# A change to a kernel

A Trainium2 kernel in raw Bass. Each change is traced through the code before it is run; then its result is given, and at the end why.

## The inputs

From the reference program:

~~~python
D_MODEL = 1024
BATCH = 1
SEQ = 1024
DEPTH = 2
GRID_W = 64
CTX_LEN = 256
N_EVEN = (DEPTH + 1) // 2
N_ODD = DEPTH // 2
EPS = 1e-6
CHUNK = 128
A_WIDTH = D_MODEL // 2
A_GROUPS = 4
A_GROUP_W = A_WIDTH // A_GROUPS
B_WIDTH = D_MODEL // 2
B_CH = 16
B_GROUPS = B_WIDTH // B_CH
B_STATE = 64
EVEN_IN = 3 * A_WIDTH + 2 * B_WIDTH
EVEN_MIX = A_WIDTH + B_WIDTH
HEAD_DIM = 128
N_Q = D_MODEL // HEAD_DIM
N_KV = 2
Q_PER_KV = N_Q // N_KV
C_WIDTH = N_Q * HEAD_DIM
KV_WIDTH = N_KV * HEAD_DIM
ODD_IN = 2 * C_WIDTH + 2 * KV_WIDTH
Q_BLOCK = 128
ROPE_THETA = 10000.0
ROPE_PAIRS = HEAD_DIM // 4
kernel_name = "hybrid_gmlp_s5_gqa_prefix_trunk"
~~~

The reference program's inputs, by name, type and shape:

~~~text
x: float32 [1, 1024, 1024]
c: float32 [1, 1024]
ctx: float32 [1, 256, 1024]
c_ctx: float32 [1024]
norm_g: float32 [2, 1024]
w_mod: float32 [2, 1024, 3072]
b_mod: float32 [2, 3072]
we_in: float32 [1, 1024, 2560]
we_out: float32 [1, 1024, 1024]
gm_v_g: float32 [1, 512]
gm_w_s: float32 [1, 4, 128, 128]
gm_b_s: float32 [1, 4, 128]
s5_lam_re: float32 [1, 2, 32, 64]
s5_lam_im: float32 [1, 2, 32, 64]
s5_log_dt: float32 [1, 2, 32]
s5_b_re: float32 [1, 2, 32, 64, 16]
s5_b_im: float32 [1, 2, 32, 64, 16]
s5_c_re: float32 [1, 2, 32, 16, 64]
s5_c_im: float32 [1, 2, 32, 16, 64]
s5_d: float32 [1, 512]
s5_w_glu: float32 [1, 512, 512]
s5_b_glu: float32 [1, 512]
wo_in: float32 [1, 1024, 2560]
wo_out: float32 [1, 1024, 1024]
q_norm_g: float32 [1, 128]
k_norm_g: float32 [1, 128]
final_g: float32 [1024]
~~~

## The kernel

This version passes the check below. Parts that the changes do not touch are left out, as marked.

~~~python
import math
from contextlib import ExitStack
import numpy as np
from concourse import mybir
F32 = mybir.dt.float32
F32R = mybir.dt.float32r
I32 = mybir.dt.int32
ACT = mybir.ActivationFunctionType
ALU = mybir.AluOpType
AX = mybir.AxisListType
P = 128
D = 1024
KT = D // P
NCTX, SEQ = 256, 1024
TOK = NCTX + SEQ
CT, LT = NCTX // P, SEQ // P
TT = CT + LT
EPS = 1e-6
# ... lines 19 to 21 left out
G = 32
HC = 16
NS = 64
NCH = TOK // CH
# ... lines 26 to 32 left out
QC = 256
# ... lines 34 to 40 stand in the diff
        def sb(name, n, dt=F32):
            return es.enter_context(nc.sbuf_tensor(name, [P, n], dt))
        def sem(name):
            return es.enter_context(nc.semaphore(name))
# ... lines 45 to 51 left out
        def region(name, n, *layouts):
            got = []
            for i, parts in enumerate(layouts):
                with ExitStack() as own:
                    at = 0
                    for part, offset, words in parts:
                        if offset > at:
                            own.enter_context(nc.sbuf_tensor(f"{name}_skip{i}_{at}", [P, offset - at], F32))
                        got.append(own.enter_context(nc.sbuf_tensor(part, [P, words], F32R))[:, :])
                        at = offset + words
            return [sb(name, n)] + got
        RA, a_hi, ot_hi_a, p_lo, p_hi = region("region_a", 10240, [("a_hi", 0, 10240)],
                                               [("ot_hi_a", 0, 5120), ("p_lo", 5120, 2560), ("p_hi", 7680, 2560)])
        RB, b_lo, ones_r, nm, KTh, KTl, Vl = region(
            "region_b", 10240, [("b_lo", 0, 10240)], [("ones_r", 1152, P), ("neg_max", 1280, 1024), ("k_t_hi", 5120, 2560), ("k_t_lo", 7680, 2560)],
            [("v_lo", 2560, 2560)])
        RC, c_lo, Vh, ot_hi_c = region("region_c", 10240, [("c_lo", 0, 10240)], [("v_hi", 0, 2560), ("ot_hi_c", 6144, 3072)])
        RD, OTl, qTh, qTl = region("region_d", (NCH + 1) * 2 * G, [("ot_lo", 0, 8192), ("q_t_hi", 8192, 1024), ("q_t_lo", 9216, 1024)])
# ... lines 70 to 74 left out
        small = sb("small", 336)
        L8 = sb("lam8", P)
        rt = sb("rec_tmp", P)
        mrow = sb("mod_row", P)
        ps = es.enter_context(nc.psum_tensor("ps", [P, 8, 512], F32))
# ... lines 80 to 94 left out
        modc = [sm(48).rearrange("p (b c) -> p b c", c=2) for _ in range(2)]
        hA = [sm(16).rearrange("p (k c) -> p k c", c=2) for _ in range(2)]
        ssq, msq, rstd = sm(10), sm(10), sm(10)
        smax = sm(8).rearrange("p (i h) -> p i h", i=2)
        rinv = sm(HPK)
        epsc, onec = sm(1), sm(1)
# ... lines 101 to 107 stand in the diff
        hT0 = RB[:, :].rearrange("p (k t) -> p k t", t=TOK)
# ... lines 109 to 140 left out
        OTh = [(ot_hi_a[:, D * t:D * t + D] if t < 5 else ot_hi_c[:, D * (t - 5):D * (t - 4)]).rearrange("p (h q) -> p h q", q=P)
# ... lines 142 to 147 stand in the diff
        xstg = [ring[:, 2 * SLOT + 1280 * i:2 * SLOT + 1280 * i + 1280].rearrange("p (s n) -> p s n", n=NCH) for i in (0, 1, 2, 0)]
        BB = RD[:, 1024:2048].rearrange("p (r g h) -> p r g h", r=2, h=HC)
        Cx = RD[:, 2048:3072].rearrange("p (r g h) -> p r g h", r=2, h=HC)
# ... lines 151 to 173 left out
        (dt, xe, kf, rr, ex, mg, s_, c_, r2, odd, sg, sn, cn, lr, li, fr, fi, t1, t2, t3, den, msk, t4, th) = s5t
        even, sin_sign, cos_sign = ex, msk, t4
        param_ops = []
        ki, kj = shc(G).bitcast(I32), shc(G).bitcast(I32)
# ... lines 178 to 186 left out
        fgb = shared[:, 1024:2048]
        qjunk = shared[:, 2304:2560]
# ... lines 189 to 210 stand in the diff
            sem("cop_out"), sem("k_mm"), sem("k_ev"), sem("kt_out"), sem("mod_tr"))
        s_h_hi, s_xs_mm, s_xs_ev, s_h_lod, s_ws_tr, s_ws_ev = (
            sem("h_hi"), sem("xs_mm"), sem("xs_ev"), sem("h_lod"), sem("ws_tr"), sem("ws_ev"))
# ... lines 214 to 238 left out
        s_u_in, s_u_in3, s_gb_in, s_y_in, s_y_in3, s_k_dd, s_ga_half, s_pchain, s_trig = (
            sem("u_in"), sem("u_in3"), sem("gb_in"), sem("y_in"), sem("y_in3"), sem("k_dd"), sem("ga_half"), sem("pchain"), sem("trig"))
        ld_x = [sem(f"ld_x{i}") for i in range(5)]
        w_in = [sem(f"w_in{i}") for i in range(NSLOT)]
# ... lines 243 to 249 stand in the diff
        splits = front + [("out0", q) for q in range(4)] + [("kv", q) for q in range(2)]
# ... lines 251 to 255 left out
        before = {u: ([None] + [w for w in uses[:i] if place[w][0] == place[u][0]])[-1] for i, u in enumerate(uses)}
# ... lines 257 to 274 left out
        def slot_raw(u):
            return slot(u)[:, 0:SLOT // 2].rearrange("p (k n) -> p k n", n=QC)
# ... lines 277 to 288 stand in the diff
        def f_bank(j):
# ... lines 290 to 303 left out
        def _(sp):
# ... lines 305 to 332 left out
            def token_loads(dst, name):
                sp.dma_start(dst[:, 0:CT, :], ctx_in[0].rearrange("(t p) f -> p t f", p=P)).then_inc(name[0], 16)
                for t in range(0, LT, 2):
# ... lines 336 to 350 stand in the diff
            sp.wait_ge(s_par_ok, 1)
            sp.dma_start(wsraw, gm_w_s[0].rearrange("g p q -> p g q")).then_inc(s_ld_ws, 16)
# ... lines 353 to 422 left out
            for i in range(2 * LT):
                if i >= 2:
                    sp.wait_ge(s_a_gr, i - 1)
                sp.dma_start(gbuf[:, i % 2], gate_d[i // 2, i % 2].rearrange("p h q -> p (h q)")).then_inc(s_gate_in[i % 2], 16)
# ... lines 427 to 433 stand in the diff
# ... lines 434 to 440 left out
        def _(pool):
            g = nc.gpsimd
            n = [0]
            def step(ins):
                n[0] += 1
                ins.then_inc(s_pchain, 1)
                pool.wait_ge(s_pchain, n[0])
            def tt(o, a, b, op):
                step(g.tensor_tensor(o, a, b, op))
            def ts(o, a, s1, op1, s2=None, op2=ALU.bypass):
# ... lines 451 to 456 stand in the diff
                tt(c_, c_, r2, ALU.mult)
# ... lines 458 to 502 left out
            def weights_rest(u):
                pool.wait_ge(s_w_hi, splits.index(u) + 1)
                wh, wl = slot_parts(u)
                g.tensor_tensor(wl, slot_raw(u), wh.bitcast(F32), ALU.subtract).then_inc(s_w_lo, 1)
# ... lines 507 to 548 left out
        def _(act):
            a = nc.scalar
            def copy(o, i):
                return a.activation(o, i, ACT.Copy)
            act.dma_start(ident[:], ident_in).then_inc(s_ld_const, 16)
# ... lines 554 to 562 stand in the diff
                a.activation(junk, Xt, ACT.Square, accum_out=ssq[:, t:t + 1]).then_inc(done, 1)
            def weights_round(u):
                act.wait_ge(w_in[place[u][0]], 16 * (place[u][1] + 1))
                copy(slot_parts(u)[0], slot_raw(u)).then_inc(s_w_hi, 1)
            def mod_row(m):
                act.wait_ge(s_mod_mm, m + 1)
                if m:
                    act.wait_ge(s_mod_tr, m)
                copy(mrow[:], ps[:, 6, 0:P]).then_inc(s_mod_row, 1)
# ... lines 572 to 591 left out
            def between_tiles(work):
                for kind, i in work:
# ... lines 594 to 606 left out
                    if kind == "vg":
                        act.wait_ge(s_vn_ok, 1)
                        for t in range(i, i + 5):
# ... lines 610 to 657 stand in the diff
                between_tiles(after_v.get(t, ()))
# ... lines 659 to 750 left out
            for j in range(12):
                act.wait_ge(s_glu_mm, j + 1)
                nt = NCH * SCH[j % 3][1]
                a.activation(ps[:, j % 4, 0:nt], ps[:, j % 4, 0:nt], ACT.Sigmoid,
                             bias=bglu[:, j // 3:j // 3 + 1]).then_inc(s_glu_sg, 1)
# ... lines 756 to 758 left out
# ... lines 759 to 765 stand in the diff
                    a.activation(xn[t], x1[:, t], ACT.Copy, scale=rstd[:, t:t + 1]).then_inc(s_xna, 1)
            for q, (t0, nt) in enumerate(CHUNKS):
                for t in range(t0 // P, (t0 + nt) // P):
# ... lines 769 to 773 left out
# ... lines 774 to 780 stand in the diff
            def head_squares(bank, c0, nh, seen):
# ... lines 782 to 864 left out
        def _(dve):
            v = nc.vector
            n = [0]
            def step(ins):
                n[0] += 1
                ins.then_inc(s_chain, 1)
                dve.wait_ge(s_chain, n[0])
            def tt(o, a, b, op):
                step(v.tensor_tensor(o, a, b, op))
            def ts(o, a, s1, op1, s2=None, op2=ALU.bypass):
                step(v.tensor_scalar(o, a, s1, s2, op1, op2))
            def cp(o, a):
                step(v.tensor_copy(o, a))
# ... lines 878 to 883 left out
            def row_rstd(c):
                ts(msq[:, c], ssq[:, c], 1.0 / D, ALU.mult, EPS, ALU.add)
                refined(ssq[:, c], msq[:, c], rstd[:, c])
# ... lines 887 to 890 left out
            def weights_rest(u):
                dve.wait_ge(s_w_hi, splits.index(u) + 1)
                wh, wl = slot_parts(u)
                v.tensor_tensor(wl, slot_raw(u), wh.bitcast(F32), ALU.subtract).then_inc(s_w_lo, 1)
            def exp_(o, xin):
# ... lines 896 to 908 left out
                cp(ki, kf)
# ... lines 910 to 940 stand in the diff
                                ps[:, 7, 256 * e:256 * e + 256].rearrange("p (a b c) -> p a b c", a=2, c=32)[:, :, :, 0:2],
                                bmod[0][:, 0:16].rearrange("p (a e b) -> p e a b", a=2, e=2)[:, e].unsqueeze(3).broadcast_to([P, 2, 4, 2]),
                                ALU.add).then_inc(s_mod_ev, 1)
                dve.wait_ge(s_mod_ev, e + 1)
                ks = slice(4 * e, 4 * e + 4)
                ts(hA[0][:, ks], modc[0][:, 8 + 4 * e:12 + 4 * e], 1.0, ALU.add)
                v.tensor_tensor(hA[0][:, ks], hA[0][:, ks], ng[0][:, ks].unsqueeze(2).broadcast_to([P, 4, 2]), ALU.mult).then_inc(s_mod_ok, 1)
                dve.wait_ge(s_mod_ok, e + 1)
            def h_rest(e, q):
# ... lines 950 to 961 stand in the diff
# ... lines 962 to 968 left out
# ... lines 969 to 987 stand in the diff
                                bmod[l][:, b0:b1].unsqueeze(2).broadcast_to([P, b1 - b0, 2]), ALU.add).then_inc(s_mod_ev, 1)
                dve.wait_ge(s_mod_ev, {6: 3, 10: 4, 12: 5}[k])
            def make_a(l):
                ts(hA[l], modc[l][:, 8:16], 1.0, ALU.add)
# ... lines 992 to 998 stand in the diff
            tt(tmp, braw[:, 1], F[1], ALU.mult)
# ... lines 1000 to 1005 left out
            def build_cl(half):
# ... lines 1007 to 1009 left out
                for q in range(4):
# ... lines 1011 to 1020 left out
                    tt(CL[:, 1, g4], CL[:, 1, g4], cltmp, ALU.subtract)
# ... lines 1022 to 1028 stand in the diff
                v.tensor_tensor(Kt[0:HC, :, 0], Kt[0:HC, :, 0], ddtmp[0:HC], ALU.add).then_inc(s_k_dd, 1)
            def build_bl(q):
# ... lines 1031 to 1041 left out
                v.tensor_tensor(bl[:, 1], bl[:, 1], btmp, ALU.add).then_inc(s_bl_ok, 1)
# ... lines 1043 to 1051 stand in the diff
                step(v.bn_aggr(mv[:, t], bnst))
            ts(msq.unsqueeze(2), mv[:, :, 1:2], EPS, ALU.add)
# ... lines 1054 to 1059 stand in the diff
            dve.wait_ge(s_rt_ok, 1)
            refined(ssq, msq, rstd)
            v.scalar_tensor_tensor(out=msq, in0=mv[:, :, 0], scalar=-1.0, in1=rstd, op0=ALU.mult, op1=ALU.mult).then_inc(s_vn_ok, 1)
# ... lines 1063 to 1224 left out
            for j, (q, t) in enumerate(out_order):
                dve.wait_ge(s_o_mm, j + 1)
                if j >= 2:
                    dve.wait_ge(s_o_ok, j - 1)
# ... lines 1229 to 1235 stand in the diff
                if q == 3 and t == 3:
                    for k in range(KT):
                        h1_full(0, k)
# ... lines 1239 to 1245 stand in the diff
                if q == 3 and t == 7:
# ... lines 1247 to 1253 stand in the diff
            for k in range(KT):
# ... lines 1255 to 1369 left out
            sums_inverse(2 * LT - 1)
# ... lines 1371 to 1377 stand in the diff
                if j > 2 * LT + 2 and j % 2:
# ... lines 1379 to 1384 left out
        def _(pe):
            te = nc.tensor
# ... lines 1387 to 1390 left out
            def tr(o, i):
                m = i.shape[0]
                return te.transpose(o, i, ident[0:m, 0:m])
            pe.wait_ge(s_ld_const, 16)
            def mods(m):
                if m in off_ring:
                    pe.wait_ge(*{2: (s_ld_v, 16), 3: (s_ld_ws, 16)}[m])
                    w = off_ring[m].rearrange("p (k n) -> p k n", n=512)
                else:
                    w = slot_kn(arrived(*M[m]))
                if m:
                    pe.wait_ge(s_mod_row, m)
                for k in range(KT):
                    for f in range(4):
                        last = te.matmul(ps[32 * f:32 * f + 2, 6, 0:P], cond[:, k], w[:, k, P * f:P * f + P],
                                         start=k == 0, stop=k == KT - 1)
# ... lines 1407 to 1412 stand in the diff
                tr(ps[:, 7, P * i:P * i + P], mrow[:]).then_inc(s_mod_tr, 1)
            pe.wait_ge(s_consts, 3)
            pe.wait_ge(s_cond_ok, 1)
            def to_features(q, Xr, x_ok, tr_done, readers):
                t0, nt = CHUNKS[q]
                for k in range(KT):
                    j = KT * q + k
                    if j >= 4:
                        readers(j - 4)
                    for t in range(nt // P):
                        if k == 0:
# ... lines 1424 to 1452 stand in the diff
            def lags(half):
# ... lines 1454 to 1483 left out
            def between_tiles(work):
                for kind, i in work:
                    if kind == "mods":
# ... lines 1487 to 1492 stand in the diff
# ... lines 1493 to 1495 left out
                    if kind == "lags":
                        lags(i)
# ... lines 1498 to 1511 stand in the diff
                o = ps[:, bank, 0:nt]
                for k in ks:
                    th, tl = tokens(k)
                    te.matmul(o, wh[:, k, fs], th, start=k == 0, stop=False)
                    te.matmul(o, wh[:, k, fs], tl, start=False, stop=False)
# ... lines 1517 to 1546 stand in the diff
                t0, nt = CHUNKS[q]
# ... lines 1548 to 1842 left out
def kernel(**inputs):
# ... lines 1844 to 1847 left out
    def declare(name, a):
        arrays[name] = a
        args.append(nc.dram_tensor(name, a.shape, mybir.dt.from_np(a.dtype), kind="ExternalInput").ap())
# ... lines 1851 to 1853 left out
    laid = {name: inputs[name] for name in names}
    order = np.arange(W).reshape(FB, 8, HC).transpose(0, 2, 1).reshape(W)
    laid["we_in"], laid["we_out"] = inputs["we_in"].copy(), inputs["we_out"].copy()
    for part in (3, 4):
        laid["we_in"][:, :, part * W:part * W + W] = inputs["we_in"][:, :, part * W + order]
# ... lines 1859 to 1871 stand in the diff
# ... lines 1872 to 1879 left out
~~~

## The check

Each version is built for the chip and then run in the instruction-level simulator with its race detector on. The run must end, and the outputs must be finite and agree with the reference within bounds. A version can fail by a data race, a semaphore race, a deadlock, NaN or inf, wrong values, a read of memory that it has not written, or a refusal by the build. The simulator fills memory that was never written with NaN and refuses most reads of bytes that still belong to an earlier tile. The race detector takes semaphore waits and drains, with what follows from them, as order. Queue order serves between TensorE's matmuls and transposes, except in the row-tile case below; on another engine it does not order a compute instruction's write after an earlier compute instruction's read, whatever the distance. It also counts as data races, when nothing orders them, two engines on one PSUM bank and 32-partition quadrant, reads included; two matmuls from different row tiles of one tiling mode into one bank and quadrant; and two Pool instructions in which different Q7 cores both read or both write the same 16 partitions, the cores being counted from each operand's start partition. A wait on an engine's compute instruction covers its earlier compute instructions. Most reads of SBUF or PSUM bytes last written under another tensor's name are refused, padding included.

## Change 1, to the kernel above

~~~diff
--- before.py
+++ after.py
@@ -34,7 +34,7 @@
 CHUNKS = [(0, 256), (256, 512), (768, 512)]
 LN2_HI, LN2_LO = 0.693359375, -2.12194440e-4
 PIO2 = (1.5703125, 4.83751296997e-4, 7.54978995489e-8)
-def build(nc, x, ctx_in, cols_in, w_mod, we_in, we_out, gm_w_s, gm_b_s,
+def build(nc, x, ctx_in, xt_in, cols_in, w_mod, we_in, we_out, gm_w_s, gm_b_s,
           lam_in, s5_log_dt, b_in, c_in, s5_d, s5_w_glu, wo_in, wo_out, q_norm_g, k_norm_g, final_g,
           ident_in, cos_in, sin_in, out):
     with ExitStack() as es:
@@ -101,7 +101,7 @@
         bnst = sm(6)
         mv = sm(20).rearrange("p (t a) -> p t a", a=2)
         dT = sm(G)
-        X = RA[:, :].rearrange("p (t f) -> p t f", f=D)
+        XQ = RA[:, :].rearrange("p (k t) -> p k t", t=TOK)
         hi, h_lo = (q.rearrange("p (k t) -> p k t", t=TOK) for q in (a_hi, b_lo))
         NP, LAG = 5, 4
         p_lo, p_hi = (q.rearrange("p (s q) -> p s q", q=512) for q in (p_lo, p_hi))
@@ -142,6 +142,7 @@
                for t in range(LT)]
         fjunk = RC[:, 0:1024]
         zt = RB[:, 8192:10240].rearrange("p (a n) -> p a n", a=8)
+        rstd_rows = RD[:, 5120:5120 + TOK]
         braw = RD[:, 0:1024].rearrange("p (r g h) -> p r g h", r=2, h=HC)
         bstage = RD[:, 0:1024].rearrange("p (a m) -> p a m", a=2)
         cltmp = RD[:, 9728:10240].rearrange("p (g k o) -> p g k o", g=4, o=HC)
@@ -189,22 +190,22 @@
         qss, qms, qrs = (shared[:, 2048 + 84 * i:2132 + 84 * i] for i in range(3))
         s_ld_const, s_ld_par, s_ld_b, s_ld_v, s_ld_ws, s_ld_bs = (
             sem("ld_const"), sem("ld_par"), sem("ld_b"), sem("ld_v"), sem("ld_ws"), sem("ld_bs"))
-        s_ld_d, s_ld_gain, s_ld_fin, s_stored, s_w_hi, s_w_lo = (
-            sem("ld_d"), sem("ld_gain"), sem("ld_fin"), sem("stored"), sem("w_hi"), sem("w_lo"))
-        s_mod_ev, s_rt0, s_rs0, s_xna, s_mod_row = (
-            sem("mod_ev"), sem("rt0"), sem("rs0"), sem("xna"), sem("mod_row"))
+        s_ld_gain, s_stored, s_w_hi, s_w_lo = (
+            sem("ld_gain"), sem("stored"), sem("w_hi"), sem("w_lo"))
+        s_mod_ev, s_rt, s_rs0, s_xna, s_mod_row = (
+            sem("mod_ev"), sem("rt"), sem("rs0"), sem("xna"), sem("mod_row"))
         s_x1 = [sem(f"x1_{i}") for i in range(4)]
         s_gate_out, s_gate_in = ([sem(f"{n}{i}") for i in range(2)] for n in ("gate_out", "gate_in"))
-        s_mix_hi, s_sq1, s_rt1, s_xn1, s_h1_tr = (
-            sem("mix_hi"), sem("sq1"), sem("rt1"), sem("xn1"), sem("h1_tr"))
+        s_mix_hi, s_sq1, s_xn1, s_h1_tr = (
+            sem("mix_hi"), sem("sq1"), sem("xn1"), sem("h1_tr"))
         s_h1_hi, s_h1_t, s_h1_lo, s_a_oh, s_a_ol = (
             sem("h1_hi"), sem("h1_t"), sem("h1_lo"), sem("a_oh"), sem("a_ol"))
         s_chain, s_ld_cols, s_consts, s_par_ok, s_cond_ok = (
             sem("chain"), sem("ld_cols"), sem("consts"), sem("par_ok"), sem("cond_ok"))
         s_mod_mm, s_mod_ok, s_sq, s_rt_req, s_rt_ok = (
             sem("mod_mm"), sem("mod_ok"), sem("sq"), sem("rt_req"), sem("rt_ok"))
-        s_h_tr, s_h_eva, s_h_evd, s_v_mm, s_v_ev = (
-            sem("h_tr"), sem("h_eva"), sem("h_evd"), sem("v_mm"), sem("v_ev"))
+        s_bc_mm, s_bc_ok, s_z, s_v_mm, s_v_ev, s_ss_mm, s_z2 = (
+            sem("bc_mm"), sem("bc_ok"), sem("z"), sem("v_mm"), sem("v_ev"), sem("ss_mm"), sem("z2"))
         s_vn_ok, s_vg_ok, s_bl_ok, s_bl_tr, s_bl_ev, s_cl_ok = (
             sem("vn_ok"), sem("vg_ok"), sem("bl_ok"), sem("bl_tr"), sem("bl_ev"), sem("cl_ok"))
         s_cop_out, s_k_mm, s_k_ev, s_kt_out, s_mod_tr = (
@@ -243,7 +244,7 @@
         M = [("mod0", b) for b in (0, 2, 1, 3, 4, 5)] + [("mod1", b) for b in range(6)]
         off_ring = {2: RC[:, 0:SLOT], 3: RC[:, 5120:5120 + SLOT]}
         front = [(kind, q) for kind in ("v", "xs", "gb", "u", "ga") for q in range(2)]
-        early = [(M[0], 0), (M[1], 1), (("v", 0), 2), (("v", 1), 0), (M[4], 1), (M[5], 1), (("xs", 0), 1), (("xs", 1), 0),
+        early = [(M[0], 0), (("v", 0), 2), (M[1], 1), (("v", 1), 0), (M[4], 1), (M[5], 1), (("xs", 0), 1), (("xs", 1), 0),
                  (("gb", 0), 1), (("bop", 0), 0), (("bop", 1), 2), (("gb", 1), 0), (M[6], 2), (("u", 0), 2), (("u", 1), 1),
                  (M[7], 0), (M[8], 0), (M[9], 0), (("ga", 0), 2), (M[10], 0), (M[11], 0), (("ga", 1), 1), (("ct", 0), 0),
                  (("ct", 1), 2), (("ct", 2), 1), (("ct", 3), 0), (("out0", 0), 2), (("glu", 0), 1)]
@@ -277,12 +278,16 @@
         def slot_parts(u):
             i = place[u][0]
             return [q.rearrange("p (k n) -> p k n", n=QC) for q in (w_split[2 * i + 1], w_split[2 * i])]
+        BCB = (2, 3, 7)
+        def sums(q):
+            t0, nt = CHUNKS[q]
+            return ps[:, 6, P:P + nt // P] if q == 2 else ps[:, q, 0:nt // P]
         VB = (4, 5, 0, 1, 2, 3, 4, 5, 4, 5)
         CB = (6, 7, 4, 5)
-        after_v = {1: [("mods", 4)], 2: [("cols", 4)], 5: [("mods", 5)], 6: [("cols", 5), ("xs", 0)], 7: [("bop", 0)], 8: [("bop", 4)],
-                   9: [("lags", 0)]}
-        after_xs = {0: [("xs", 1)], 2: [("bop", 8)], 4: [("ws", 0)], 5: [("lags", 1)], 6: [("gb", 0), ("bop", 12)], 7: [("vg", 0)],
-                    8: [("vg", 5)]}
+        after_v = {1: [("bc", 2)], 2: [("mods", 4)], 3: [("cols", 4)], 5: [("mods", 5)], 6: [("cols", 5)], 7: [("xs", 0), ("bop", 0)],
+                   9: [("bop", 4)]}
+        after_xs = {1: [("xs", 1)], 2: [("lags", 0)], 4: [("bop", 8)], 5: [("ws", 0)], 7: [("lags", 1)], 8: [("gb", 0), ("bop", 12)],
+                    9: [("vg", 0)], 10: [("vg", 5)]}
         after_f = {2: [("mods", 6)], 3: [("cols", 6)], 5: [("u", 0)], 8: [("u", 1)], 13: [("mods", 7)], 14: [("cols", 7)],
                    15: [("mods", 8)], 16: [("cols", 8)], 17: [("mods", 9)], 18: [("cols", 9), ("ga", 0)], 21: [("mods", 10)],
                    22: [("cols", 10)], 23: [("mods", 11), ("ga", 1)], 24: [("cols", 11)]}
@@ -336,15 +341,27 @@
                     sp.dma_start(dst[:, CT + t:CT + t + 2, :],
                                  x[0, t * P:(t + 2) * P, :].rearrange("(t p) f -> p t f", p=P)).then_inc(name[1 + t // 2], 16)
             sp.dma_start(colv, cols_in).then_inc(s_ld_cols, 16)
-            token_loads(X, ld_x)
-            ring_load(*M[0])
-            ring_load(*M[1])
-            ring_load("v", 0)
-            for m, done in ((2, s_ld_v), (3, s_ld_ws)):
+            xt = xt_in.rearrange("p (k t) -> p k t", t=TOK)
+            def feature_load(ks, q, done):
+                t0, nt = CHUNKS[q]
+                sp.dma_start(hT0[:, ks, t0:t0 + nt], xt[:, ks, t0:t0 + nt]).then_inc(done, 16)
+            def off_ring_load(m, done):
                 b = M[m][1]
                 sp.dma_start(off_ring[m].rearrange("p (k n) -> p k n", n=512),
                              w_mod[0][:, 512 * b:512 * b + 512].rearrange("(k p) n -> p k n", p=P)).then_inc(done, 16)
+            feature_load(slice(0, KT), 0, ld_x[0])
+            feature_load(slice(0, 4), 1, ld_x[1])
+            feature_load(slice(4, KT), 1, ld_x[2])
+            ring_load(*M[0])
+            ring_load("v", 0)
+            ring_load(*M[1])
             ring_load("v", 1)
+            off_ring_load(2, s_ld_v)
+            feature_load(slice(0, 4), 2, ld_x[3])
+            feature_load(slice(4, KT), 2, ld_x[4])
+            off_ring_load(3, s_ld_ws)
+            sp.dma_start(braw.rearrange("p r g h -> p (r g h)"), b_in).then_inc(s_ld_b, 16)
+            sp.dma_start(Cx.rearrange("p r g h -> p (r g h)"), c_in).then_inc(s_ld_b, 16)
             ring_load(*M[4])
             ring_load(*M[5])
             ring_load("xs", 0)
@@ -427,7 +444,7 @@
                 if i == 0:
                     sp.wait_ge(s_q_ok, 4 * LT)
                     sp.wait_ge(s_gt_ev, 6)
-                    sp.dma_start(fgb, final_g.rearrange("(o f) -> o f", o=1).broadcast_to([P, D])).then_inc(s_ld_fin, 16)
+                    sp.dma_start(fgb, final_g.rearrange("(o f) -> o f", o=1).broadcast_to([P, D])).then_inc(s_ld_gain, 16)
             sp.wait_ge(s_a_o, 2 * LT)
             for q in range(4):
                 sp.wait_ge(s_x1[q], 16)
@@ -451,6 +468,20 @@
                 step(g.tensor_scalar(o, a, s1, s2, op1, op2))
             def cp(o, a):
                 step(g.tensor_copy(o, a))
+            def scale_tokens(ks, q, n):
+                t0, nt = CHUNKS[q]
+                pool.wait_ge(s_bc_ok, q + 1)
+                z = hT0[:, ks, t0:t0 + nt]
+                g.tensor_tensor(z, z, rstd_rows[:, t0:t0 + nt].unsqueeze(1).broadcast_to([P, n, nt]), ALU.mult).then_inc(s_z, 1)
+            scale_tokens(slice(0, KT), 0, KT)
+            scale_tokens(slice(0, 4), 1, 4)
+            scale_tokens(slice(4, KT), 1, 4)
+            t0, nt = CHUNKS[2]
+            pool.wait_ge(s_sq, 5)
+            for i, m in enumerate((4, 2, 1)):
+                a, b = XQ[:, 0:m, t0:t0 + nt], XQ[:, m:2 * m, t0:t0 + nt]
+                g.tensor_tensor(a, a, b, ALU.add).then_inc(s_z, 1)
+                pool.wait_ge(s_z, 4 + i)
             pool.wait_ge(s_trig, 1)
             ts(c_, r2, -1.0 / 3628800, ALU.mult, 1.0 / 40320, ALU.add)
             for q in (-1.0 / 720, 1.0 / 24, -0.5, 1.0):
@@ -554,9 +585,7 @@
             act.dma_start(lam2, lam_in).then_inc(s_ld_par, 16)
             for d in range(2):
                 act.dma_start(ldt[d * NS:(d + 1) * NS], s5_log_dt[0, d:d + 1].broadcast_to([NS, G])).then_inc(s_ld_par, 16)
-            act.dma_start(braw.rearrange("p r g h -> p (r g h)"), b_in).then_inc(s_ld_b, 16)
-            act.dma_start(Cx.rearrange("p r g h -> p (r g h)"), c_in).then_inc(s_ld_b, 16)
-            act.dma_start(dT[0:HC], s5_d).then_inc(s_ld_d, 16)
+            act.dma_start(dT[0:HC], s5_d).then_inc(s_ld_b, 16)
             def squares(Xt, junk, t, done):
                 if t:
                     act.wait_ge(done, t)
@@ -610,48 +639,57 @@
                             a.activation(vt[:, t], vt[:, t], ACT.Identity, bias=msq[:, t:t + 1], scale=rstd[:, t:t + 1]).then_inc(s_vg_ok, 1)
             act.wait_ge(s_ld_cols, 16)
             a.activation(cond, cond, ACT.Silu).then_inc(s_cond_ok, 1)
-            for t in range(TT):
-                act.wait_ge(ld_x[t // 2], 16)
-                squares(X[:, t], RB[:, 0:D], t, s_sq)
-            act.wait_ge(s_sq, TT)
-            act.wait_ge(s_consts, 2)
-            a.activation(rstd, ssq, ACT.Sqrt, bias=epsc, scale=1.0 / D).then_inc(s_rt0, 1)
-            act.wait_ge(s_rs0, 1)
-            for t in range(0, TT, 2):
-                a.activation(X[:, t], X[:, t], ACT.Copy, scale=rstd[:, t:t + 1]).then_inc(s_xna, 1)
-                if t == 4:
-                    mod_row(0)
-            def raw_evac(q, ks):
+            def feature_squares(i, ks, q):
                 t0, nt = CHUNKS[q]
-                for k in ks:
-                    j = KT * q + k
-                    act.wait_ge(s_h_tr, j + 1)
-                    copy(hT0[:, k, t0:t0 + nt], ps[:, j % 4, 0:nt]).then_inc(s_h_eva, 1)
+                act.wait_ge(ld_x[i], 16)
+                a.activation(XQ[:, ks, t0:t0 + nt], hT0[:, ks, t0:t0 + nt], ACT.Square).then_inc(s_sq, 1)
+            def token_cols(q):
+                t0, nt = CHUNKS[q]
+                return slice(t0 // P, (t0 + nt) // P)
+            def token_root(q):
+                act.wait_ge(s_ss_mm, q + 1)
+                act.wait_ge(s_consts, 2)
+                a.activation(rstd[:, token_cols(q)], sums(q), ACT.Sqrt, bias=epsc, scale=1.0 / D).then_inc(s_rt, 1)
+            def rstd_copy(q):
+                t0, nt = CHUNKS[q]
+                act.wait_ge(s_bc_mm, q + 1)
+                copy(rstd_rows[:, t0:t0 + nt], ps[:, BCB[q], 0:nt]).then_inc(s_bc_ok, 1)
             def h_round(e, q):
                 t0, nt = CHUNKS[q]
                 ci = 1 if q == 0 else 0
-                act.wait_ge(s_h_eva, 5 * q + 5)
-                act.wait_ge(s_h_evd, 3 * q + 3)
+                act.wait_ge(s_z, 1 if q == 0 else 2 + e)
                 act.wait_ge(s_mod_ok, e + 1)
                 for k in range(4 * e, 4 * e + 4):
                     a.activation(hi[:, k, t0:t0 + nt], hT0[:, k, t0:t0 + nt], ACT.Identity,
                                  bias=modc[0][:, k, ci:ci + 1], scale=hA[0][:, k, ci:ci + 1]).then_inc(s_h_hi, 1)
-            raw_evac(0, (0, 2, 3, 5, 6))
+            def h_round2():
+                t0, nt = CHUNKS[2]
+                for k in range(KT):
+                    act.wait_ge(s_z2, k + 1)
+                    a.activation(hi[:, k, t0:t0 + nt], hT0[:, k, t0:t0 + nt], ACT.Identity,
+                                 bias=modc[0][:, k, 0:1]).then_inc(s_h_hi, 1)
+            feature_squares(0, slice(0, KT), 0)
+            feature_squares(1, slice(0, 4), 1)
+            token_root(0)
+            feature_squares(2, slice(4, KT), 1)
+            token_root(1)
+            rstd_copy(0)
+            weights_round(("v", 0))
+            mod_row(0)
+            rstd_copy(1)
             mod_row(1)
-            raw_evac(1, (0, 2, 3, 5, 6))
-            weights_round(("v", 0))
-            act.wait_ge(s_h_tr, 16)
             h_round(0, 0)
+            h_round(0, 1)
+            weights_round(("v", 1))
             mod_row(2)
-            h_round(0, 1)
-            raw_evac(2, (0, 2, 3, 5, 6))
-            act.wait_ge(s_h_tr, 24)
+            feature_squares(3, slice(0, 4), 2)
+            feature_squares(4, slice(4, KT), 2)
             mod_row(3)
-            h_round(0, 2)
             h_round(1, 0)
             h_round(1, 1)
-            weights_round(("v", 1))
-            h_round(1, 2)
+            token_root(2)
+            rstd_copy(2)
+            h_round2()
             for t in range(TT):
                 act.wait_ge(s_v_mm, t + 1)
                 copy(vt[:, t], ps[:, VB[t], :]).then_inc(s_v_ev, 1)
@@ -759,7 +797,7 @@
             for u in splits[splits.index(("out0", 2)):splits.index(("kv", 0)) + 1]:
                 weights_round(u)
             def x1_norms(q, tiles):
-                act.wait_ge(s_rs0, q + 1)
+                act.wait_ge(s_rs0, q + 3)
                 for t in tiles:
                     if t == 3:
                         act.wait_ge(s_x1[0], 16)
@@ -774,7 +812,7 @@
                     squares(x1[:, t], xjunk, t, s_sq1)
                 act.wait_ge(s_sq1, (t0 + nt) // P)
                 cols = slice(t0 // P, (t0 + nt) // P)
-                a.activation(rstd[:, cols], ssq[:, cols], ACT.Sqrt, bias=epsc, scale=1.0 / D).then_inc(s_rt1, 1)
+                a.activation(rstd[:, cols], ssq[:, cols], ACT.Sqrt, bias=epsc, scale=1.0 / D).then_inc(s_rt, 1)
                 if q:
                     x1_norms(q, (4 * q - 1, 4 * q + 1))
             h1_evac(2)
@@ -910,31 +948,33 @@
                 ts(kj, ki, 23, ALU.logical_shift_left)
                 tt(ex, ex, kj.bitcast(F32), ALU.mult)
                 tt(o, ex, msk, ALU.mult)
+            def token_rstd(q):
+                t0, nt = CHUNKS[q]
+                c = slice(t0 // P, (t0 + nt) // P)
+                dve.wait_ge(s_rt, q + 1)
+                ts(msq[:, c], sums(q), 1.0 / D, ALU.mult, EPS, ALU.add)
+                step(v.reciprocal(rstd[:, c], rstd[:, c]))
+                tt(ssq[:, c], rstd[:, c], rstd[:, c], ALU.mult)
+                tt(ssq[:, c], ssq[:, c], msq[:, c], ALU.mult)
+                ts(ssq[:, c], ssq[:, c], -0.5, ALU.mult, 1.5, ALU.add)
+                v.tensor_tensor(rstd[:, c], rstd[:, c], ssq[:, c], ALU.mult).then_inc(s_rs0, 1)
             exp_(dt, ldt)
+            token_rstd(0)
+            token_rstd(1)
             tt(xe, lamr, dt, ALU.mult)
-            exp_(mg, xe)
             tt(th, lami, dt, ALU.mult)
-            ts(ki, th, 2.0 / math.pi, ALU.mult)
-            cp(kf, ki)
-            cp(rr, th)
+            ts(kj, th, 2.0 / math.pi, ALU.mult)
+            cp(odd, kj)
+            cp(sg, th)
             for q in PIO2:
-                ts(t1, kf, -q, ALU.mult)
-                tt(rr, rr, t1, ALU.add)
-            tt(r2, rr, rr, ALU.mult)
+                ts(t1, odd, -q, ALU.mult)
+                tt(sg, sg, t1, ALU.add)
+            tt(r2, sg, sg, ALU.mult)
             ts(s_, r2, 1.0 / 362880, ALU.mult, -1.0 / 5040, ALU.add)
             for q in (1.0 / 120, -1.0 / 6, 1.0):
                 tt(s_, s_, r2, ALU.mult)
                 ts(s_, s_, q, ALU.add)
-            tt(s_, s_, rr, ALU.mult)
-            dve.wait_ge(s_rt0, 1)
-            row_rstd(slice(0, TT))
-            v.tensor_copy(small[:, 335:336], small[:, 0:1]).then_inc(s_rs0, 1)
-            def raw_evac(q, ks):
-                t0, nt = CHUNKS[q]
-                for k in ks:
-                    j = KT * q + k
-                    dve.wait_ge(s_h_tr, j + 1)
-                    v.tensor_copy(hT0[:, k, t0:t0 + nt], ps[:, j % 4, 0:nt]).then_inc(s_h_evd, 1)
+            tt(s_, s_, sg, ALU.mult)
             def half_evac(e):
                 dve.wait_ge(s_mod_tr, 2 * e + 2)
                 v.tensor_tensor(modc[0][:, 0:16].rearrange("p (a e b) c -> p e a b c", a=2, e=2)[:, e],
@@ -950,12 +990,30 @@
                 t0, nt = CHUNKS[q]
                 ci = 1 if q == 0 else 0
                 for k in range(4 * e, 4 * e + 4):
-                    dve.wait_ge(s_h_hi, 12 * e + 4 * q + k % 4 + 1)
+                    dve.wait_ge(s_h_hi, 8 * e + 4 * q + k % 4 + 1)
                     z = hT0[:, k, t0:t0 + nt]
                     ts(z, z, hA[0][:, k, ci:ci + 1], ALU.mult, modc[0][:, k, ci:ci + 1], ALU.add)
                     v.tensor_tensor(h_lo[:, k, t0:t0 + nt], z, hi[:, k, t0:t0 + nt].bitcast(F32), ALU.subtract).then_inc(s_h_lod, 1)
-            for t in range(1, TT, 2):
-                v.tensor_scalar(X[:, t], X[:, t], rstd[:, t:t + 1], None, ALU.mult).then_inc(s_xn1, 1)
+            def h_last(ks):
+                t0, nt = CHUNKS[2]
+                if ks[0] == 0:
+                    dve.wait_ge(s_bc_ok, 3)
+                for k in ks:
+                    z = hT0[:, k, t0:t0 + nt]
+                    v.scalar_tensor_tensor(out=z, in0=z, scalar=hA[0][:, k, 0:1], in1=rstd_rows[:, t0:t0 + nt],
+                                           op0=ALU.mult, op1=ALU.mult).then_inc(s_z2, 1)
+                for k in ks:
+                    dve.wait_ge(s_h_hi, 16 + k + 1)
+                    v.scalar_tensor_tensor(out=h_lo[:, k, t0:t0 + nt], in0=hT0[:, k, t0:t0 + nt], scalar=modc[0][:, k, 0:1],
+                                           in1=hi[:, k, t0:t0 + nt].bitcast(F32), op0=ALU.add, op1=ALU.subtract).then_inc(s_h_lod, 1)
+            weights_rest(("v", 0))
+            half_evac(0)
+            h_rest(0, 0)
+            h_rest(0, 1)
+            weights_rest(("v", 1))
+            exp_(mg, xe)
+            cp(kf, odd)
+            ts(ki, odd, 1.0, ALU.mult)
             ts(kj, ki, 1, ALU.bitwise_and)
             cp(odd, kj)
             ts(even, odd, -1.0, ALU.mult, 1.0, ALU.add)
@@ -969,19 +1027,12 @@
             tt(th, lami, lami, ALU.mult)
             tt(den, den, th, ALU.add)
             v.reciprocal(den, den).then_inc(s_trig, 1)
-            raw_evac(0, (1, 4, 7))
-            half_evac(0)
-            raw_evac(1, (1, 4, 7))
-            weights_rest(("v", 0))
-            h_rest(0, 0)
-            h_rest(0, 1)
-            raw_evac(2, (1, 4, 7))
             half_evac(1)
-            h_rest(0, 2)
             h_rest(1, 0)
             h_rest(1, 1)
-            weights_rest(("v", 1))
-            h_rest(1, 2)
+            token_rstd(2)
+            h_last(range(4))
+            h_last(range(4, KT))
             def mod_evac(l, k, b0, b1):
                 dve.wait_ge(s_mod_tr, k)
                 v.tensor_tensor(modc[l][:, b0:b1], ps[:, 7, 0:32 * (b1 - b0)].rearrange("p (b c) -> p b c", c=32)[:, :, 0:2],
@@ -992,7 +1043,7 @@
                 v.tensor_tensor(hA[l], hA[l], ng[l].unsqueeze(2).broadcast_to([P, KT, 2]), ALU.mult).then_inc(s_mod_ok, 1)
                 dve.wait_ge(s_mod_ok, l + 2)
             dve.wait_ge(s_pchain, param_ops[0])
-            dve.wait_ge(s_ld_b, 16 * 2)
+            dve.wait_ge(s_ld_b, 16 * 3)
             F = [q.unsqueeze(2).broadcast_to([P, G, HC]) for q in (fr, fi)]
             tmp = ctmp.rearrange("p (g h) -> p g h", h=HC)
             tt(BB[:, 0], braw[:, 0], F[0], ALU.mult)
@@ -1022,7 +1073,6 @@
                 v.tensor_copy(cltmp[:, 0, 0, :], cltmp[:, 0, 1, :]).then_inc(s_cl_ok, 1)
                 dve.wait_ge(s_cl_ok, half + 1)
             def k_diagonal(half):
-                dve.wait_ge(s_ld_d, 16)
                 dve.wait_ge(s_k_ev, 2 * half + 2)
                 g16 = slice(16 * half, 16 * half + 16)
                 tt(ddtmp[0:HC], ident[0:HC, 0:HC].unsqueeze(1).broadcast_to([HC, 16, HC]), dT[0:HC, g16].unsqueeze(2).broadcast_to([HC, 16, HC]), ALU.mult)
@@ -1043,9 +1093,8 @@
                 dve.wait_ge(s_bl_ok, q + 1)
             build_bl(0)
             build_bl(1)
-            mod_evac(0, 6, 16, 24)
+            weights_rest(("xs", 0))
             build_cl(0)
-            weights_rest(("xs", 0))
             for t in range(TT):
                 dve.wait_ge(s_v_ev, t + 1)
                 step(v.bn_stats(bnst, vt[:, t]))
@@ -1054,6 +1103,7 @@
             v.tensor_copy(ssq, msq).then_inc(s_rt_req, 1)
             build_bl(2)
             weights_rest(("xs", 1))
+            mod_evac(0, 6, 16, 24)
             k_diagonal(0)
             build_cl(1)
             build_bl(3)
@@ -1229,7 +1279,7 @@
                 v.tensor_tensor(otmp[:, j % 2], ps[:, 4 + j % 4, 0:QC],
                                 gtb[:, 1 if t < CT else 0, QC * q:QC * q + QC], ALU.mult).then_inc(s_o_t, 1)
                 if q == 3 and t == 2:
-                    dve.wait_ge(s_rt1, 1)
+                    dve.wait_ge(s_rt, 4)
                     row_rstd(slice(0, 2))
                     x1_norm(0)
                     x1_norm(1)
@@ -1239,7 +1289,7 @@
                 if q == 3 and t == 5:
                     h1_rest(0)
                 if q == 3 and t == 6:
-                    dve.wait_ge(s_rt1, 2)
+                    dve.wait_ge(s_rt, 5)
                     x1_rstd(slice(2, 6))
                     x1_norm(2)
                     x1_norm(4)
@@ -1247,7 +1297,7 @@
                     for k in range(KT):
                         h1_full(1, k)
             h1_rest(1)
-            dve.wait_ge(s_rt1, 3)
+            dve.wait_ge(s_rt, 6)
             x1_rstd(slice(6, 10))
             x1_norm(6)
             x1_norm(8)
@@ -1371,7 +1421,7 @@
             z_evac(2)
             gate_over_sums(2 * LT - 1)
             output(2 * LT - 1)
-            dve.wait_ge(s_ld_fin, 16)
+            dve.wait_ge(s_ld_gain, 16 * 5)
             for j in range(3, 4 * LT + 2):
                 if j < 4 * LT:
                     z_evac(j)
@@ -1407,6 +1457,8 @@
                 last.then_inc(s_mod_mm, 1)
             def mod_cols(m):
                 pe.wait_ge(s_mod_row, m + 1)
+                if m == 4:
+                    pe.wait_ge(s_bc_ok, 3)
                 if m in (2, 4, 6, 10):
                     pe.wait_ge(s_mod_ev, {2: 1, 4: 2, 6: 3, 10: 4}[m])
                 i = m % 6 % 4
@@ -1424,29 +1476,38 @@
                             pe.wait_ge(*x_ok(t0 // P + t))
                         last = tr(ps[:, j % 4, t * P:t * P + P], Xr[t0 // P + t][:, P * k:P * k + P])
                     last.then_inc(tr_done, 1)
-            def h0_readers(j):
-                q, k = divmod(j, KT)
-                if k in (1, 4, 7):
-                    pe.wait_ge(s_h_evd, 3 * q + (1, 4, 7).index(k) + 1)
-                else:
-                    pe.wait_ge(s_h_eva, 5 * q + (0, 2, 3, 5, 6).index(k) + 1)
-            def x0_ok(t):
-                return s_xn1 if t % 2 else s_xna, t // 2 + 1
             def x1_ok(t):
                 if t >= 3 and t % 2:
-                    return s_xna, TT // 2 + (t - 1) // 2
-                return s_xn1, TT // 2 + (t + 1 if t < 3 else t // 2 + 2)
+                    return s_xna, (t - 1) // 2
+                return s_xn1, (t + 1 if t < 3 else t // 2 + 2)
             def h1_readers(j):
                 pe.wait_ge(s_h1_t, j + 1)
-            x0 = ([X[:, t] for t in range(TT)], x0_ok, s_h_tr, h0_readers)
+            def token_sums(q, e):
+                t0, nt = CHUNKS[q]
+                for i in range(nt // P):
+                    for k in (range(KT) if e is None else range(4 * e, 4 * e + 4)):
+                        last = te.matmul(sums(q)[:, i:i + 1], XQ[:, k, t0 + P * i:t0 + P * i + P], onec, start=k == 0 and i == 0,
+                                         stop=k == KT - 1 and i == nt // P - 1)
+                return last
+            def rstd_across(q):
+                t0, nt = CHUNKS[q]
+                pe.wait_ge(s_rs0, q + 1)
+                for i in range(nt // P):
+                    t = t0 // P + i
+                    last = tr(ps[:, BCB[q], P * i:P * i + P], rstd[:, t:t + 1].broadcast_to([P, P]))
+                last.then_inc(s_bc_mm, 1)
+            pe.wait_ge(s_sq, 1)
+            token_sums(0, None).then_inc(s_ss_mm, 1)
+            pe.wait_ge(s_sq, 2)
+            token_sums(1, 0)
+            pe.wait_ge(s_sq, 3)
+            token_sums(1, 1).then_inc(s_ss_mm, 1)
+            rstd_across(0)
             mods(0)
+            rstd_across(1)
             mod_cols(0)
-            to_features(0, *x0)
             mods(1)
             mod_cols(1)
-            to_features(1, *x0)
-            mods(2)
-            mod_cols(2)
             def split_of(u):
                 pe.wait_ge(s_w_lo, splits.index(u) + 1)
                 return slot_parts(u)
@@ -1487,6 +1548,9 @@
                         mods(i)
                     if kind == "cols":
                         mod_cols(i)
+                    if kind == "bc":
+                        pe.wait_ge(s_mod_ev, 2)
+                        rstd_across(i)
                     if kind == "ws":
                         pe.wait_ge(s_mod_row, 6)
                         pe.wait_ge(s_ld_ws, 32)
@@ -1498,14 +1562,14 @@
                     if kind == "bop":
                         for j in range(i, i + 4):
                             bop_transposes(j)
-            def token_part(weights, bank, c0, tokens, ks=range(KT), last_k=KT - 1):
+            def token_part(weights, bank, c0, tokens, ks=range(KT), first=True, stop=True):
                 wh, wl = weights
                 o = ps[:, bank, c0:c0 + QC]
                 for k in ks:
                     th, tl = tokens(k)
-                    te.matmul(o, th, wh[:, k], start=k == 0, stop=False)
+                    te.matmul(o, th, wh[:, k], start=first and k == 0, stop=False)
                     te.matmul(o, th, wl[:, k], start=False, stop=False)
-                    last = te.matmul(o, tl, wh[:, k], start=False, stop=k == last_k)
+                    last = te.matmul(o, tl, wh[:, k], start=False, stop=stop and k == KT - 1)
                 return last
             def feature_part(weights, bank, fs, tokens, nt, ks):
                 wh, wl = weights
@@ -1517,30 +1581,37 @@
                     last = te.matmul(o, wl[:, k, fs], th, start=False, stop=k == KT - 1)
                 return last
             def v_part(w, t, q, ks=range(KT)):
-                return token_part(w, VB[t], QC * q, lambda k: [z[:, k, t * P:t * P + P] for z in (hi, h_lo)], ks)
-            ws = split_of(("v", 0))
+                return token_part(w, VB[t], QC * q, lambda k: [z[:, k, t * P:t * P + P] for z in (hi, h_lo)], ks,
+                                  first=q == 0, stop=q == 1)
+            ws = [split_of(("v", 0))]
             for t in range(6):
                 if t == 2:
-                    to_features(2, *x0)
+                    mods(2)
+                    mod_cols(2)
+                for k in range(4):
+                    if t in (0, 2):
+                        pe.wait_ge(s_h_lod, k + 1 if t == 0 else k + 5)
+                    v_part(ws[0], t, 0, (k,))
+            ws.append(split_of(("v", 1)))
+            for t in range(6):
+                if t == 2:
                     mods(3)
+                if t == 3:
                     mod_cols(3)
-                if t in (0, 2):
-                    pe.wait_ge(s_h_lod, {0: 4, 2: 8}[t])
-                if t >= 2:
-                    h0_readers(18 + t)
-                v_part(ws, t, 0, range(4))
-            for t in range(6):
-                if t in (0, 2):
-                    pe.wait_ge(s_h_lod, {0: 16, 2: 20}[t])
-                v_part(ws, t, 0, range(4, KT))
-            ws = [ws, split_of(("v", 1))]
+                v_part(ws[1], t, 1, range(4))
+            t0, nt = CHUNKS[2]
+            pe.wait_ge(s_z, 6)
+            for i in range(nt // P):
+                last = te.matmul(sums(2)[:, i:i + 1], XQ[:, 0, t0 + P * i:t0 + P * i + P], onec, start=True, stop=True)
+            last.then_inc(s_ss_mm, 1)
             for t in range(TT):
-                if t == 6:
-                    pe.wait_ge(s_h_lod, 24)
+                if t in (0, 2, 6):
+                    pe.wait_ge(s_h_lod, {0: 12, 2: 16, 6: 24}[t])
                 if t >= 6:
                     pe.wait_ge(s_v_ev, t - 5 if t < 8 else t - 1)
-                    v_part(ws[0], t, 0)
-                v_part(ws[1], t, 1).then_inc(s_v_mm, 1)
+                ks = range(4 if t < 6 else 0, KT)
+                v_part(ws[0], t, 0, ks)
+                v_part(ws[1], t, 1, ks).then_inc(s_v_mm, 1)
                 between_tiles(after_v.get(t, ()))
             def f_part(j, kind, bank, ks=range(KT)):
                 fb, q = divmod(j, 3)
@@ -1859,13 +1930,14 @@
     laid["we_out"][:, W:2 * W] = inputs["we_out"][:, W + order]
     laid["s5_w_glu"] = inputs["s5_w_glu"][:, order][:, :, order]
     laid["s5_b_glu"] = inputs["s5_b_glu"][:, order]
+    laid["xt"] = np.concatenate([inputs["ctx"][0], inputs["x"][0]]).T.reshape(KT, P, TOK).transpose(1, 0, 2).reshape(P, KT * TOK)
     rows = [laid[name].reshape(-1, P) for name in ("c", "c_ctx", "b_mod", "norm_g", "s5_b_glu", "gm_v_g")]
     laid["cols"] = np.concatenate(rows).T
     laid["lam"] = np.stack([inputs[name][0].transpose(0, 2, 1).reshape(P, G) for name in ("s5_lam_re", "s5_lam_im")], 1).reshape(P, 2 * G)
     laid["s5_b"] = np.stack([inputs[name][0].transpose(0, 2, 1, 3).reshape(P, G * HC) for name in ("s5_b_re", "s5_b_im")], 1).reshape(P, -1)
     laid["s5_c"] = np.stack([inputs[name][0].transpose(0, 3, 1, 2).reshape(P, G * HC) for name in ("s5_c_re", "s5_c_im")], 1).reshape(P, -1)
     laid["s5_d"] = inputs["s5_d"].reshape(G, HC).T
-    for name in ("x", "ctx", "cols", "w_mod", "we_in", "we_out", "gm_w_s", "gm_b_s", "lam", "s5_log_dt", "s5_b", "s5_c",
+    for name in ("x", "ctx", "xt", "cols", "w_mod", "we_in", "we_out", "gm_w_s", "gm_b_s", "lam", "s5_log_dt", "s5_b", "s5_c",
                  "s5_d", "s5_w_glu", "wo_in", "wo_out", "q_norm_g", "k_norm_g", "final_g"):
         declare(f"in_{name}", np.ascontiguousarray(laid[name]))
     freqs = 10000.0 ** (-np.arange(HD // 4, dtype=np.float32) / np.float32(HD // 4))
~~~

### Trace

1. The diff, in order.
- `xt_in` joins the signature. `X` becomes `XQ`, a feature-major view of RA. `rstd_rows = RD[:, 5120:6400]` is new.
- Semaphores: `s_rt` replaces `s_rt0` and `s_rt1`; `s_bc_mm`, `s_bc_ok`, `s_z`, `s_ss_mm`, `s_z2` are added; the `h_tr` and `h_ev` ones go, as do `ld_d` and `ld_fin`.
- `early`: order only; `after_v` gains `("bc", 2)`, and `("lags", 0)` moves from `after_v` to `after_xs`, the rest being order. `BCB` uses banks 2, 3, 7; `sums` uses banks 0, 1 and 6 (columns 128:132).
- SP loads hT0 directly and takes over braw and Cx. Pool scales tokens and folds the squares of chunk 2.
- ACT squares, takes roots, copies rows and rounds. DVE gets `token_rstd`, `h_last` and a reordered trig part; `mod_evac(0, 6, 16, 24)` moves later.
- PE gets `token_sums`, `rstd_across` and interleaved `v_part` groups. The host adds `xt`.

2. First data. `feature_squares(0..2)` waits for `ld_x[i]` and writes XQ. PE waits `s_sq` at 1, 2, 3, matching one increment per call. The stationary operand is XQ [128 features, 128 tokens] and the moving operand `onec` [128,1], so token sums land on partitions. `pe.wait_ge(s_consts, 3)` still stands ahead. The `onec` write itself is in a left-out line.

3. Do the sums accumulate rightly with `start=k == 0 and i == 0`? For q=1, the start at i=0, k=0 clears the bits of bank 1. Columns 1, 2, 3 then meet clear bits at k=0, overwrite, and add afterwards. The second call (k 4..7) never starts. The Trainium skill's PSUM page gives this as the working idiom for groups on disjoint columns. For q=2 the Pool folds 8 planes by 4, 2, 1 with waits `s_z` 4, 5, 6, and each column is one complete matmul.

4. Banks 0 and 1: ACT `token_root` reads, then DVE reads after `s_rt`; PE waits `s_rs0` 1 and 2 before any V tile. Banks 2 and 3 are read by `rstd_copy`, which precedes `h_round(0, 0)`; PE reaches V tiles 4 and 5 only after `s_h_lod` 4. Ordered.

5. Bank 6 for `sums(2)`: does it meet `mod_row(3)`? `mod_cols(3)` waits `s_mod_row` 4 before those matmuls. The next `mods(4)` runs after tile 2, while `("bc", 2)` after tile 1 waits `s_rs0` 3, hence both reads. Bank 7: `rstd_across(2)` waits `s_mod_ev` 2, and `mod_cols(4)` waits `s_bc_ok` 3. Closed by those lines.

6. Normalising in place. Pool waits `s_bc_ok` 1 or 2, which follows all three early squares on ACT. `h_round` waits `s_z` 1 for q=0, and 2 or 3 for q=1. ACT order (0,0), (0,1), (1,0), (1,1) gives `s_h_hi` 4, 8, 12, 16; DVE's `8 * e + 4 * q + k % 4 + 1` gives 1, 5, 9, 13 as first values. These match.

7. Does `hi` overwrite squares that PE still reads? Both lie in region A. `token_root(q)` waits `s_ss_mm` q+1 before hi of that chunk for q=0, 1, and again for q=2 before `h_round2`. Pool's reads of chunk 2 are covered through `s_z` 6. No conflict.

8. `h_last`: first k=0 writes z (`s_z2` 1), ACT rounds it (`s_h_hi` 17), and DVE waits 17 before reading z. The last k=7 waits 24. The same-engine read after write on DVE is thus ordered through ACT. `h_lo` is written over z element by element, after ACT's read. The value is x·hA·rstd + bias in both parts. `s_h_lod` totals 24, as PE wants at t=6.

9. V groups. `first=q == 0`: in bank VB[t], the q=0 start clears the bank; q=1 with k=0 finds columns 256:512 clear and overwrites. For t<6 the later k 4..7 add to both; for t≥6 q=0 goes first. `stop` comes once per bank, with q=1, before `s_v_mm`. Whether a left-out caller passes the dropped `last_k` cannot be seen.

10. Is there a cycle? PE `mods(2)` needs off-ring load 2, behind `ring_load("v", 1)` in slot 0, which needs M[0] used: done. PE's second loop needs `weights_rest(("v", 1))`, after `h_rest(0, 1)`, which needs only `h_round(0, 1)`. DVE `half_evac(1)` needs `mod_cols(3)`, which needs ACT `mod_row(3)` after squares 3 and 4. `token_rstd(2)` needs `sums(2)`, which needs nothing later on DVE. `rstd_copy(2)` needs V tiles 0 and 1, hence `s_h_lod` 16, before `token_rstd(2)` on DVE. No cycle.

11. Trig order. `exp_(mg, xe)` now follows the reduction. The quotient is kept in `odd` and the remainder in `sg`, then `cp(kf, odd)` and `ts(ki, odd, 1.0)` restore what `exp_` used. `r2` and `s_` must survive `exp_`, whose first lines are left out. Pool's cosine part waits `s_trig`.

12. Counts. `s_rt` is 3 after the front, then 4, 5, 6. `s_rs0` is 3, so `q + 3` gives 4 for q=1, one beyond. `s_xna` and `s_xn1` lose five each, as `x1_ok` does. `s_ld_b` waits 48, all three loads. `s_ld_gain` at 80 needs four earlier loads, left out. For `s_ld_ws` at 16, wsraw follows `ring_load(*M[5])`, which waits for `mods(4)`, after `mods(3)`.

13. `mod_evac(0, 6, 16, 24)` reads bank 7 and formerly preceded `build_cl(0)`, so `s_cl_ok` 1 implied it. Now it does not. Would `lags(0)` write bank 7? The body of `lags`, its banks and its waits are left out, so no fault can be claimed. `mod_cols(6)` still waits `s_mod_ev` 3. The other occupants of RD[5120:6400] are equally unseen.

14. Forecast: all printed chains close. The riskiest new access is `sums(2)` in bank 6 between modulation rows, closed by `pe.wait_ge(s_mod_row, m + 1)` before it and `pe.wait_ge(s_rs0, q + 1)` after. The remaining doubt is the weakened order of the bank 7 evacuation, which would show as a data race. A pass is expected.

Verdict before the run: it passes the check (chance of passing: 64 in 100).

### Result

The version passed the check. It also gave the right result on a Trainium2 chip.

## Why change 1 passed

A near version failed with a data race:

~~~text
PsumBankConflict: PSUM bank conflict (core 0): Activation READ(ps) and the earlier PE WRITE(ps) both use PSUM bank 1, partitions 0-31, and nothing orders them: the earlier instruction is PE instruction #21 and engine Activation is only synchronized with PE instructions through #16.
Prior Instruction I-6456 :  PE Matmult out=[dt.float32@ps_set+515:[[4096, 128], [1, 1]]] in=[dt.float32@small_set+259:[[336, 128], [1, 1]], dt.float32@region_a_set+384:[[10240, 128], [1, 128]]] start_tensor_calc=True stop_tensor_calc=False tile_size=(128, 128) tile_position=(0, 0) 
[cut]
~~~

From that version to this one (the hunks that bear on the fault; 12 others are left out):

~~~diff
--- before.py
+++ after.py
@@ -282,5 +282,5 @@
         def sums(q):
             t0, nt = CHUNKS[q]
-            return ps[:, 6, P:P + nt // P] if q == 2 else ps[:, 1, t0 // P:(t0 + nt) // P]
+            return ps[:, 6, P:P + nt // P] if q == 2 else ps[:, q, 0:nt // P]
         VB = (4, 5, 0, 1, 2, 3, 4, 5, 4, 5)
         CB = (6, 7, 4, 5)
@@ -1488,5 +1487,6 @@
                 for i in range(nt // P):
                     for k in (range(KT) if e is None else range(4 * e, 4 * e + 4)):
-                        last = te.matmul(sums(q)[:, i:i + 1], XQ[:, k, t0 + P * i:t0 + P * i + P], onec, start=k == 0, stop=k == KT - 1)
+                        last = te.matmul(sums(q)[:, i:i + 1], XQ[:, k, t0 + P * i:t0 + P * i + P], onec, start=k == 0 and i == 0,
+                                         stop=k == KT - 1 and i == nt // P - 1)
                 return last
             def rstd_across(q):
@@ -1563,12 +1563,12 @@
                         for j in range(i, i + 4):
                             bop_transposes(j)
-            def token_part(weights, bank, c0, tokens, ks=range(KT), last_k=KT - 1):
+            def token_part(weights, bank, c0, tokens, ks=range(KT), first=True, stop=True):
                 wh, wl = weights
                 o = ps[:, bank, c0:c0 + QC]
                 for k in ks:
                     th, tl = tokens(k)
-                    te.matmul(o, th, wh[:, k], start=k == 0, stop=False)
+                    te.matmul(o, th, wh[:, k], start=first and k == 0, stop=False)
                     te.matmul(o, th, wl[:, k], start=False, stop=False)
-                    last = te.matmul(o, tl, wh[:, k], start=False, stop=k == last_k)
+                    last = te.matmul(o, tl, wh[:, k], start=False, stop=stop and k == KT - 1)
                 return last
             def feature_part(weights, bank, fs, tokens, nt, ks):
@@ -1582,5 +1582,6 @@
                 return last
             def v_part(w, t, q, ks=range(KT)):
-                return token_part(w, VB[t], QC * q, lambda k: [z[:, k, t * P:t * P + P] for z in (hi, h_lo)], ks)
+                return token_part(w, VB[t], QC * q, lambda k: [z[:, k, t * P:t * P + P] for z in (hi, h_lo)], ks,
+                                  first=q == 0, stop=q == 1)
             ws = [split_of(("v", 0))]
             for t in range(6):
~~~

The easiest place to break is `token_root(0)` on ACT. It waits `s_ss_mm` 1 and reads the sums of chunk 0, while PE, held only by `s_sq` 2, may already run `token_sums(1, 0)`. Nothing orders the two, so they need different banks. `ps[:, q, 0:nt // P]` gives them bank 0 and bank 1.

The near version used `ps[:, 1, t0 // P:(t0 + nt) // P]`, one bank with disjoint columns. The message counts it out. `token_sums(0, None)` is 2·8 = 16 matmuls, the "#16" that ACT is synchronized through. `#21` is i=1, k=0 of `token_sums(1, 0)`: output 515 = 512 + 3, input 384 = 256 + 128. The text is cut before naming the ACT read, but in ACT's printed order only `token_root(0)` reads PSUM between the waits for `s_ss_mm` 1 and 2. The bank rule comes from the check and the PSUM page, where a collision is a hardware error.

The second guard is the start flag. By the PSUM page, a start clears the whole bank's bits on the quadrants it writes, here all of them. The near version's `start=k == 0` per column would drop the k 0..3 part of chunk 1's earlier columns when k 4..7 came. In `token_part`, q=1's start would likewise drop the k 0..3 part of the q=0 half of V tiles 0 to 5 when its k 4..7 came. `k == 0 and i == 0` and `first=q == 0` prevent both. Those wrong values were not run, since the race was reported first.

The trace in hindsight. Steps 3 and 9 carry the forecast: they apply the start rule to the column sums and to the interleaved V groups. Step 4 orders reads against later V tiles but never asks whether `token_root(0)` can meet `token_sums(1, 0)`, the risk that the near run shows; only the separate banks close it.

Step 10 is false in "needs V tiles 0 and 1, hence `s_h_lod` 16". The waits are `{0: 12, 2: 16, 6: 24}` and `("bc", 2)` comes after tile 1, so 12 is enough; the absence of a cycle stands.

Steps 2, 9, 11, 12 and 13 leave points to left-out lines: the `onec` write, other `token_part` callers, `exp_`, four gain loads, `lags` and the other users of RD. The pass settles these for the simulator; on the chip the reported fact is a right result.

To carry over. When small PSUM sums for successive chunks are read by another engine while TensorE goes on, check banks, not columns. When accumulation groups sharing a bank and quadrant are interleaved, check that only the first matmul issued there has the start flag.
